# A change to a kernel

A Trainium2 kernel in raw Bass. Each change is traced through the code before it is run; then its result is given, and at the end why.

## The inputs

From the reference program:

~~~python
D_MODEL = 2048
BATCH = 1
SEQ = 256
DEPTH = 1
DEC_BATCH = 8
DEC_SEQ = 1
PAST_LEN = 2048
PAGE_SIZE = 128
N_QK_HEADS = 16
N_V_HEADS = 32
HEAD_K = 128
HEAD_V = 128
KEY_DIM = N_QK_HEADS * HEAD_K
VAL_DIM = N_V_HEADS * HEAD_V
QKV_DIM = 2 * KEY_DIM + VAL_DIM
QKV_CONV = 4
CHUNK = 64
SC_DIM = D_MODEL
SC_CONV = 3
D_FF = ((8 * D_MODEL // 3 + 255) // 256) * 256
PLE_DIM = 256
EPS = 1e-6
IN_SIZES = (KEY_DIM, KEY_DIM, VAL_DIM, VAL_DIM, N_V_HEADS, N_V_HEADS,
            SC_DIM, SC_DIM, SC_DIM, D_MODEL, D_MODEL)
IN_DIM = sum(IN_SIZES)
IN_SPLITS = tuple(int(s) for s in np.cumsum(IN_SIZES)[:-1])
kernel_name = "hybrid_gdn_shortconv_decode_step"
_drawn_inputs = setup_inputs
def setup_inputs(seed: int = 0) -> dict:
    key = jax.random.key(seed)
    ks = jax.random.split(key, 32)
    f32 = jnp.float32
    def nrm(k, shape, scale):
        return jax.random.normal(k, shape, f32) * scale
    def gain(k, shape):
        return 1.0 + 0.02 * jax.random.normal(k, shape, f32)
    return {
        "x_prompt": nrm(ks[0], (BATCH, SEQ, D_MODEL), 1.0),
        "x_sample": nrm(ks[1], (DEC_BATCH, DEC_SEQ, D_MODEL), 1.0),
        "state_gdn": nrm(ks[2], (DEPTH, DEC_BATCH, N_V_HEADS, HEAD_K, HEAD_V), 0.05),
        "state_qkv_conv": nrm(ks[3], (DEPTH, DEC_BATCH, QKV_CONV - 1, QKV_DIM), 1.0),
        "state_short_conv": nrm(ks[4], (DEPTH, DEC_BATCH, SC_CONV - 1, SC_DIM), 1.0),
        "p_prompt": nrm(ks[5], (DEPTH, BATCH, SEQ, PLE_DIM), 1.0),
        "p_sample": nrm(ks[6], (DEPTH, DEC_BATCH, DEC_SEQ, PLE_DIM), 1.0),
        "attn_norm": gain(ks[7], (DEPTH, D_MODEL)),
        "w_in": nrm(ks[8], (DEPTH, D_MODEL, IN_DIM), D_MODEL ** -0.5),
        "qkv_conv_w": nrm(ks[9], (DEPTH, QKV_CONV, QKV_DIM), QKV_CONV ** -0.5),
        "a_log": jnp.log(jax.random.uniform(ks[10], (DEPTH, N_V_HEADS), f32, 1.0, 16.0)),
        "dt_bias": nrm(ks[11], (DEPTH, N_V_HEADS), 0.1),
        "gdn_norm": gain(ks[12], (DEPTH, HEAD_V)),
        "w_gdn_out": nrm(ks[13], (DEPTH, VAL_DIM, D_MODEL), VAL_DIM ** -0.5),
        "sconv_w": nrm(ks[14], (DEPTH, SC_CONV, SC_DIM), SC_CONV ** -0.5),
        "w_sconv_out": nrm(ks[15], (DEPTH, SC_DIM, D_MODEL), SC_DIM ** -0.5),
        "w_o": nrm(ks[16], (DEPTH, D_MODEL, D_MODEL), D_MODEL ** -0.5),
        "ffn_norm": gain(ks[17], (DEPTH, D_MODEL)),
        "w_ffn_gate": nrm(ks[18], (DEPTH, D_MODEL, D_FF), D_MODEL ** -0.5),
        "w_ffn_up": nrm(ks[19], (DEPTH, D_MODEL, D_FF), D_MODEL ** -0.5),
        "w_ffn_down": nrm(ks[20], (DEPTH, D_FF, D_MODEL), D_FF ** -0.5),
        "ple_norm": gain(ks[21], (DEPTH, D_MODEL)),
        "w_ple_gate": nrm(ks[22], (DEPTH, D_MODEL, D_MODEL), D_MODEL ** -0.5),
        "w_ple_proj": nrm(ks[23], (DEPTH, PLE_DIM, D_MODEL), PLE_DIM ** -0.5),
        "final_norm": gain(ks[24], (D_MODEL,)),
    }
def setup_inputs(seed=0):
    import zlib
    import numpy as np
    out = dict(_drawn_inputs(seed))
    spreads = {}
    factors = {'gdn_norm': 8.0, 'ffn_norm': 4.616, 'ple_norm': 8.0, 'final_norm': 2.832}
    for name, (base, spread) in spreads.items():
        noise = np.random.default_rng([zlib.crc32(name.encode()), seed]).standard_normal(out[name].shape)
        drawn = base * np.exp(spread * noise) if base else spread * noise
        out[name] = __import__('jax').numpy.asarray(drawn.astype(out[name].dtype))
    for name, factor in factors.items():
        out[name] = (out[name] * factor).astype(out[name].dtype)
    return out
~~~

## The kernel

This version passes the check below. Parts that the changes do not touch are left out, as marked.

~~~python
from contextlib import ExitStack
import concourse.bass as bass
from concourse import mybir
F32 = mybir.dt.float32
F32R = mybir.dt.float32r
I8 = mybir.dt.int8
ALU = mybir.AluOpType
ACT = mybir.ActivationFunctionType
ds = bass.ds
P = 128
COLS = 256
KT = 4
# ... lines 13 to 15 left out
CH = 128
SB = 32
QC = 8
EPS = 1e-6
# ... lines 20 to 38 stand in the diff
        self.kind, self.arg, self.kt0, self.xready = kind, arg, kt0, xready
class Phase:
    def __init__(self, name, iters, pairs):
        self.name, self.iters, self.pairs = name, iters, pairs
        self.pieces = sum(len(q.kts) for q in pairs)
        assert iters == 1 or (self.pieces % RAW == 0 and len(pairs) % 2 == 0), name
def trunk(nc, I, O):
    D = I["w_in"].shape[1]
    T = I["x_prompt"].shape[1]
    NB = I["x_sample"].shape[0]
    N = T + NB
    DTL = D // P
    HV = I["state_gdn"].shape[2]
# ... lines 52 to 58 left out
    PD = I["w_ple_proj"].shape[1]
# ... lines 60 to 66 left out
    BLK = T // P
    NCH = T // CH
    assert NCH == 2 and NG == NPB == 8 and NB == 8
    base = (nc.sbuf_base + 63) // 64 * 64
# ... lines 71 to 85 left out
    xhi = new("xhi", [P, DTL, N], F32R)
    xlo = new("xlo", [P, DTL, N], F32R)
    below = new("below", [P, CH])
    unit = new("unit", [P, QC, SB])
    ident = new("ident", [P, P])
    ones = new("ones", [P, P])
    later = new("later", [P, CH])
    vec = new("vec", [P, 369])
# ... lines 94 to 99 left out
    o_all = new("o_all", [P, HV, N])
    yb = new("yb", [P, DTL, N])
# ... lines 102 to 142 left out
    sgB = at("sgB", [P, DTL, N], F32, regT + 4 * DTL * N)
# ... lines 144 to 159 left out
    prow = at("prow", [P, BLK + 1, PD], F32, regS)
    phi = at("phi", [P, PD // P, N], F32R, regS + 4096)
    plo = at("plo", [P, PD // P, N], F32R, regS + 8192)
    yrow = at("yrow", [P, BLK + 1, D], F32, regO + 4 * DTL * N)
    hT_d = nc.dram_tensor("h_scratch", [P, DTL * N], F32).ap()
# ... lines 165 to 169 left out
    with ctx:
        bank = [ctx.enter_context(nc.psum_tensor(f"bank{i}", [P, 512], F32)) for i in range(8)]
        def sem(name):
            return ctx.enter_context(nc.semaphore(name))
        raw_loaded = [sem(f"raw_loaded{i}") for i in range(RAW)]
        hi_ready, lo_ready, piece_used = sem("hi_ready"), sem("lo_ready"), sem("piece_used")
        pair_free = [sem("pair_free0"), sem("pair_free1")]
        xhi_ready, xlo_ready = sem("xhi_ready"), sem("xlo_ready")
        sq_ready, sum_ready, mean_ready, rstd_ready = sem("sq_ready"), sem("sum_ready"), sem("mean_ready"), sem("rstd_ready")
        act_self, dve_self, pool_self = sem("act_self"), sem("dve_self"), sem("pool_self")
        pool_passed, dve_passed = sem("pool_passed"), sem("dve_passed")
        ident_ready = sem("ident_ready")
        consts_ready, x_in, v_in, vec_turned, vec_ready = (sem(n) for n in ("consts_ready", "x_in", "v_in", "vec_turned", "vec_ready"))
        x_turned, h_copied, h_stored, col_in = (sem(n) for n in ("x_turned", "h_copied", "h_stored", "col_in"))
        soft_in, soft_ready, g_ready, rows_ready = (
            sem(n) for n in ("soft_in", "soft_ready", "g_ready", "rows_ready"))
        ea_ready, diag_ready, tok_turned, tok_ready = (sem(n) for n in ("ea_ready", "diag_ready", "tok_turned", "tok_ready"))
        z_scaled = sem("z_scaled")
        conv_done, silu_done = sem("conv_done"), sem("silu_done")
        sconv_done, yb_ready = sem("sconv_done"), sem("yb_ready")
        st_in = [sem("st_in0"), sem("st_in1")]
        st_turned, sc_in, sc_turned = sem("st_turned"), sem("sc_in"), sem("sc_turned")
        tails_turned, tails_staged, tails_stored = sem("tails_turned"), sem("tails_staged"), sem("tails_stored")
        sct_turned, sct_staged, sct_stored = sem("sct_turned"), sem("sct_staged"), sem("sct_stored")
        rows_left = sem("rows_left")
        g = {n: sem("g_" + n) for n in (
# ... lines 196 to 201 left out
        gate_scaled = sem("gate_scaled")
        s_in = [sem("s_in0"), sem("s_in1")]
        s_used, kq_ready, kq_sq, kq_sum, kq_rec, kq_root = (sem(n) for n in ("s_used", "kq_ready", "kq_sq", "kq_sum", "kq_rec", "kq_root"))
        kq_prod, kq_dot, d_ready, d_turned, d_rows, d_stored = (sem(n) for n in ("kq_prod", "kq_dot", "d_ready", "d_turned", "d_rows", "d_stored"))
        so_sq, so_sum, so_rec, so_root, so_done = (sem(n) for n in ("so_sq", "so_sum", "so_rec", "so_root", "so_done"))
        n_in = [sem("n_in0"), sem("n_in1")]
        n_scaled, n_done = sem("n_scaled"), sem("n_done")
        n_stored = [sem("n_stored0"), sem("n_stored1")]
        h_in = sem("h_in")
        fg_scaled, a_hi, a_ready = sem("fg_scaled"), sem("a_hi"), sem("a_ready")
        p_in, p_turned, pg_scaled, pg_done = sem("p_in"), sem("p_turned"), sem("pg_scaled"), sem("pg_done")
        y_ready, y_turned, y_copied, out_stored, states_shifted = (sem(n) for n in ("y_ready", "y_turned", "y_copied", "out_stored", "states_shifted"))
# ... lines 214 to 216 left out
        wo = I["w_o"].rearrange("o (k p) n -> p (o k) n", p=P)
# ... lines 218 to 225 left out
        XR = {n: i * DTL for i, n in enumerate(("attn", "yb", "o0", "o1", "mix", "ffn"))}
# ... lines 227 to 244 left out
        phases = [
# ... lines 246 to 260 left out
        for half in range(2):
            for part, lo_, n_ in (("r", 0, FP - NB), ("s", FP - NB, NB)):
                gx = lambda it, lo_=lo_, half=half: it * 2 + (half * FP + lo_)
                ax = lambda it, lo_=lo_: it * 2 + lo_
                name = f"ffn{half}{part}"
                phases.append(Phase(name, n_ // 2 if part == "s" else 1, sum([[
                    mk(wfg, lambda it, gx=gx, r=r: (gx(it) + r) * COLS, X, "fg", (ax, half, r), xr="ffn"),
                    mk(wfu, lambda it, gx=gx, r=r: (gx(it) + r) * COLS, X, "fu", (ax, half, r), xr="ffn")]
                    for r in range(2 if part == "s" else n_)], [])))
            phases.append(Phase(f"down{half}", 4, [mk(wfd, lambda it, n=n: (2 * it + n) * COLS, A, "addh", (lambda it, n=n: 2 * it + n),
                                                      kts=down, kt0=half * HALF, xr=f"act{half}") for n in range(2)]))
        phases.append(Phase("pproj", 1, [mk(wpp, lambda it, n=n: n * COLS, (phi, plo), "pp", const(n), kts=[PD // P], xr="ple_p") for n in range(NPB)]))
        phases.append(Phase("pgate_first", 1, [mk(wpg, lambda it, n=n: n * COLS, X, "pg", const(n), xr="ple") for n in range(2)]))
        phases.append(Phase("pgate", NPB // 2 - 2, [mk(wpg, lambda it, n=n: (2 * it + n) * COLS, X, "pg", (lambda it, n=n: 2 * it + n), xr="ple") for n in (2, 3)]))
        phases.append(Phase("pgate_last", 1, [mk(wpg, lambda it, n=n: n * COLS, X, "pg", const(n), xr="ple") for n in (NPB - 2, NPB - 1)]))
        pc = qc = 0
        for ph in phases:
            ph.p0, ph.q0 = pc, qc
            pc += ph.pieces * ph.iters
            qc += len(ph.pairs) * ph.iters
        PIECES = pc
# ... lines 282 to 299 stand in the diff
            return int(ph.name[5:]) - 1 if ph.name.startswith("group") else NG - 1 if ph.name == "last_group" else None
        def steps(table, ph, it, j):
            b = j - KTS if ph.name == "first" else j
            out = []
            for which, gr in (("prev", prev_of(ph, it)), ("cur", cur_of(ph, it))):
                if gr is not None:
                    at_b = table[which].get(b, ())
                    if ph.name == "first" and "first" in table:
# ... lines 308 to 313 stand in the diff
            n = ph.q0 + i
            eng.wait_ge(pair_free[n % 2], it * (len(ph.pairs) // 2) + (n // 2 + 1))
        def freed_all(eng, ph):
            n = ph.q0 + ph.iters * len(ph.pairs) - 1
            for m in (n - 1, n):
                eng.wait_ge(pair_free[m % 2], m // 2 + 1)
        PE_STEP = {"cur": {5: ("kk",), 10: ("nturn",), 11: ("qsum",), 15: ("qk",), 18: ("tails",), 19: ("vturn",),
                           26: ("pt",), 27: ("pt0",), 28: ("pe0",), 29: ("pf0",), 30: ("s1",), 31: ("ks",)},
                   "prev": {0: ("t1",), 1: ("pt1",), 2: ("pe1",), 3: ("pf1",), 4: ("o1",), 6: ("osum", "sct")},
# ... lines 323 to 331 left out
        NORM = {"first": 0, "ffn0r": 1, "pgate_first": 2}
        PREV = lambda ph: phases[phases.index(ph) - 1]
        def vcol(i):
            return vec[:, ds(i, 1)]
        block = ctx.enter_context(nc.Block())
        @block.sync
        def _(sp):
            for b in range(BLK):
                sp.dma_start(xrow[:, b, :], I["x_prompt"][0, b * P:(b + 1) * P, :]).then_inc(x_in, 16)
            sp.dma_start(xrow[0:NB, BLK, :], I["x_sample"][:, 0, :]).then_inc(x_in, 16)
            def body(ph, it):
                j = 0
                for q in ph.pairs:
                    kt = q.kt0
                    for n in q.kts:
                        p = ph.p0 + j
                        if p >= RAW:
                            sp.wait_ge(lo_ready, mul(it, ph.pieces, p - RAW + 1))
                        sp.dma_start(raw[:, p % RAW, 0:n, :], q.rows[:, kt:kt + n, ds(q.col(it), COLS)]).then_inc(raw_loaded[p % RAW], 16)
# ... lines 351 to 361 stand in the diff
                sp.dma_start(yo[0, b * P:(b + 1) * P, :], yrow[:, b, :]).then_inc(out_stored, 16)
            sp.wait_ge(y_copied, DTL // 4 * (BLK + 1))
            sp.dma_start(O["y_sample"][:, 0, :], yrow[0:NB, BLK, :]).then_inc(out_stored, 16)
            sp.wait_ge(out_stored, 16 * (BLK + 1))
            sp.wait_ge(h_stored, 16)
            sp.wait_ge(d_stored, 32)
            sp.wait_ge(g["stored"], 16 * NG)
            sp.wait_ge(tails_stored, 16 * 6 * NG)
            sp.wait_ge(sct_stored, 32 * NG)
            sp.wait_ge(states_shifted, 32)
            for i in range(2):
                sp.wait_ge(n_stored[i], 16 * NB)
        @block.gpsimd
        def _(pool):
            mine = Count(pool_self)
            pool.sem_inc(rows_left, 1)
            mine.inc(pool.memset(ident[:, :], 0.0))
# ... lines 379 to 401 left out
            pool.dma_start(hT_d, hpro[:, :, :].rearrange("p k t -> p (k t)")).then_inc(h_stored, 16)
# ... lines 403 to 501 left out
            pool.wait_ge(tails_stored, 16 * 6 * NG)
            pool.wait_ge(sct_stored, 32 * NG)
            def first_pass(b, c):
# ... lines 505 to 511 stand in the diff
                    first_pass(b, c)
            pool.wait_ge(d_rows, 1)
# ... lines 514 to 521 stand in the diff
                pool.dma_start(sD[:, s, :, :].rearrange("p j v -> p (j v)"),
                               drows[2 * b2 + s, c, :].partition_broadcast(P)).then_inc(n_in[s], 16)
            def store(c, b2, s):
                pool.wait_ge(n_done, b2 * 2 + (8 * c + s + 1))
                pool.sem_inc(pool_passed, 1)
                pool.dma_start(O["gdn_s"][0, 2 * b2 + s, 16 * c:16 * c + 16, :, :].rearrange("h k v -> k h v"), sS[:, s, :, :]).then_inc(n_stored[s], 16)
# ... lines 528 to 542 stand in the diff
            pool.dma_start(prow[0:NB, 2, :], I["p_sample"][0, :, 0, :]).then_inc(p_in, 16)
        @block.tensor
        def _(pe):
            pe.sem_inc(sc_turned, 1)
# ... lines 547 to 549 left out
            def norm_sums(n, tiles=range(DTL)):
                for kt in tiles:
                    pe.wait_ge(sq_ready, DTL * n + kt + 1)
                    src = sqr if n == 0 else sqh
                    m = mm(bank[4][:, 0:N], ones[:, :], src[:, kt, :], kt == 0, kt == DTL - 1)
                if tiles[-1] == DTL - 1:
                    m.then_inc(sum_ready, 1)
            def gdn(slot, gr):
# ... lines 558 to 654 left out
                elif slot == "o1":
# ... lines 656 to 660 left out
                    m.then_inc(g["o1"], 1)
# ... lines 662 to 666 left out
                elif slot == "sct":
                    pe.wait_ge(sconv_done, gr + 1)
                    pe.wait_ge(g["kcopied"], min(gr + 2, NG))
                    for t in range(2):
                        m = pe.transpose(B[6][0:10, t * P:(t + 1) * P], tail[:, 8 + t, 0:10], ident[:, :])
                    m.then_inc(sct_turned, 1)
# ... lines 673 to 678 stand in the diff
                    n = 0
                    for q in (Gc, prep[0:32, 3, :], prep[0:32, 5, :], prep[0:32, 6, :]):
                        for c in range(NCH):
                            src = q[:, c * CH:(c + 1) * CH]
                            pe.transpose(bank[7][:, n * 32:(n + 1) * 32], src, ident[0:32, 0:32])
# ... lines 684 to 686 left out
                elif ph.name == "sb" and j == 1:
                    pe.wait_ge(kq_sq, 1)
                    mm(bank[5][:, 0:256], ones[:, :], sq2[:, 0, :, :].rearrange("p a b -> p (a b)")).then_inc(kq_sum, 1)
                elif ph.name == "sb" and j == 4:
                    pe.wait_ge(kq_prod, 1)
                    mm(bank[6][:, 0:HK * NB], ones[:, :], sq2[:, 0, 0:HK, :].rearrange("p a b -> p (a b)")).then_inc(kq_dot, 1)
                elif ph.name == "gates":
# ... lines 694 to 726 left out
            def body(ph, it):
                j = 0
                for qi, q in enumerate(ph.pairs):
                    n = ph.q0 + qi
                    par = n % 2
                    if n >= 2:
                        pe.wait_ge(pair_free[par], it * (len(ph.pairs) // 2) + n // 2)
                    turn_states(q, ph, it, par)
                    kt, last = 0, sum(q.kts) - 1
                    for m_ in q.kts:
                        if q.rhs[0] is ahi:
                            pe.wait_ge(a_ready, FP * int(q.xready[3:]) + (kt + m_ + 1) // 2)
                        else:
                            pe.wait_ge(xlo_ready, XR[q.xready] + kt + m_)
                        pe.wait_ge(lo_ready, piece(ph, it, j))
                        sl = (ph.p0 + j) % SPLIT
                        for t in range(q.tiles):
                            for k in range(m_):
                                out = bank[2 * par + t][:, 0:N]
                                w = (whi[:, sl, k, t * P:(t + 1) * P], wlo[:, sl, k, t * P:(t + 1) * P])
                                mm(out, w[0], q.rhs[0][:, kt + k, :], kt + k == 0, False)
                                mm(out, w[0], q.rhs[1][:, kt + k, :], False, False)
                                m = mm(out, w[1], q.rhs[0][:, kt + k, :], False, kt + k == last)
                        m.then_inc(piece_used, 1)
                        kt += m_
                        extra(ph, it, j)
                        j += 1
            def work(when, ph, it):
                if when == "body":
                    return body(ph, it)
                if ph.name == "first":
                    pe.wait_ge(ident_ready, 1)
                    pe.wait_ge(v_in, 16 * 8)
                    for i in range(3):
                        r = 113 if i == 2 else P
                        m = pe.transpose(bank[i][:, 0:r], vrow[0:r, i, :], ident[0:r, 0:r])
                    m.then_inc(vec_turned, 1)
                    pe.wait_ge(vec_ready, 1)
                    pe.wait_ge(x_in, 16 * (BLK + 1))
                    for kt in range(DTL):
                        if kt >= 8:
                            pe.wait_ge(h_copied, kt - 7)
# ... lines 769 to 781 stand in the diff
            for b in range(BLK + 1):
                r = P if b < BLK else NB
                for k4 in range(DTL // 4):
# ... lines 785 to 787 left out
                    for k in range(4):
                        m = pe.transpose(bank[n % 4][0:r, k * P:(k + 1) * P], h[:, 4 * k4 + k, b * P:b * P + r], ident[:, :])
# ... lines 790 to 792 left out
        def _(act):
# ... lines 794 to 805 left out
            def split(n, at_, cnt):
                act.wait_ge(raw_loaded[at_ % RAW], n)
                if at_ >= SPLIT:
                    act.wait_ge(piece_used, cnt - SPLIT)
# ... lines 810 to 829 stand in the diff
                    act.wait_ge(silu_done, 4 * gr + 2)
                    act.activation(QK[:, 1, :].rearrange("p (b t) -> p b t", b=2), sqk[:, 0:2, 0:T], ACT.Square).then_inc(g["qsq"], 1)
                elif slot == "qroot":
# ... lines 833 to 836 left out
                    act.activation(QK[:, 1, :], QK[:, 1, :], ACT.Exp, scale=-0.5).then_inc(g["qroot"], 1)
                    act.wait_ge(g["klog"], gr + 1)
                    act.activation(klen[:, :, :], klen[:, :, :], ACT.Exp, scale=0.5).then_inc(g["klen"], 1)
# ... lines 840 to 843 left out
                elif slot == "kcopy":
# ... lines 845 to 849 left out
                    act.activation(kTok[:, :, :, :].rearrange("p a b c -> p (a b c)"), bank[6][:, :], ACT.Copy).then_inc(g["kcopied"], 1)
                elif slot == "ncopy":
                    act.wait_ge(g["nturned"], gr + 1)
                    act.activation(Nn[:, 0, :], bank[5][:, :], ACT.Copy)
                    act.activation(Nn[:, 1, :], bank[6][:, :], ACT.Copy).then_inc(g["ncopied"], 1)
# ... lines 855 to 861 left out
                elif slot == "vcopy":
# ... lines 863 to 865 left out
                    for c in range(NCH):
                        for j in range(2):
                            m = act.activation(vTok[:, c, 2 * j:2 * j + 2, :].rearrange("p b c -> p (b c)"), bank[6 + c][:, 2 * j * P:(2 * j + 2) * P], ACT.Copy,
                                               scale=klen[:, c, j:j + 1])
                    m.then_inc(g["vcopied"], 1)
                elif slot in ("t0c", "f0c"):
                    act.wait_ge(g[{"t0c": "t0", "f0c": "pe0"}[slot]], gr + 1)
                    act.activation(cs[:, 0, :], bank[6][:, :], ACT.Copy).then_inc(g[slot], 1)
                elif slot in ("t1c", "f1c"):
                    act.wait_ge(g[{"t1c": "t1", "f1c": "pe1"}[slot]], gr + 1)
                    act.activation(cs[:, 1, :], bank[5][:, :], ACT.Copy).then_inc(g[slot], 1)
                elif slot == "s1c":
                    act.wait_ge(g["s1"], gr + 1)
                    act.wait_ge(rows_left, gr + 1)
                    act.activation(S[:, :, :].rearrange("p a b -> p (a b)"), bank[5][:, :], ACT.Copy).then_inc(g["s1c"], 1)
                    act.activation(vTok[:, 0, :, :].rearrange("p b c -> p (b c)"), bank[6][:, :], ACT.Copy)
                    act.activation(PT[:, 0, :], bank[6][:, :], ACT.Square)
                elif slot == "osq":
                    act.wait_ge(g["o1"], gr + 1)
                    act.activation(vTok[:, 1, :, :].rearrange("p b c -> p (b c)"), bank[7][:, :], ACT.Copy)
                    act.activation(PT[:, 1, :], bank[7][:, :], ACT.Square).then_inc(g["osq"], 1)
                elif slot == "oroot":
                    act.wait_ge(g["osum"], gr + 1)
                    act.activation(PT[:, 0, :], bank[4][:, :], ACT.Ln, scale=1.0 / P, bias=eps[:, :])
                    act.activation(PT[:, 1, :], bank[7][:, :], ACT.Ln, scale=1.0 / P, bias=eps[:, :]).then_inc(g["olog"], 1)
                    act.wait_ge(g["olog"], gr + 1)
                    act.activation(PT[:, :, :], PT[:, :, :], ACT.Exp, scale=-0.5).then_inc(g["oroot"], 1)
                elif slot == "sct":
                    act.wait_ge(sct_turned, gr + 2)
                    act.wait_ge(rows_left, gr + 1)
                    act.activation(stg2[0:10, :, :].rearrange("p a b -> p (a b)")[:, 0:COLS], bank[6][0:10, 0:2 * P], ACT.Copy).then_inc(sct_staged, 1)
            def evac(q, ph, it, qi):
# ... lines 898 to 900 left out
                free = lambda m: m.then_inc(pair_free[par], 1)
                if q.kind == "ab":
# ... lines 903 to 916 left out
                    for c in range(NCH):
                        m = act.activation(prep[R, 6, c * CH:(c + 1) * CH], Gc[:, c * CH:(c + 1) * CH], ACT.Exp,
                                           scale=-1.0, bias=Gc[:, (c + 1) * CH - 1:(c + 1) * CH])
# ... lines 920 to 959 left out
                elif q.kind == "fu":
                    ax, half, r = q.arg
                    freed(act, ph, it, qi)
                    for t in range(2):
                        m = act.activation(ahi[:, ds((ax(it) + r) * 2 + t, 1), :], et[:, 2 + t, :].unsqueeze(1), ACT.Copy)
                    m.then_inc(a_hi, 1)
                elif q.kind == "pp":
                    act.wait_ge(piece_used, piece(ph, it, qi))
                    for t in range(2):
                        m = act.activation(pp[:, 2 * q.arg(it) + t, :], bk[t][:, 0:N], ACT.Copy)
# ... lines 970 to 972 left out
                    for t in range(2):
                        m = act.activation(et[:, t, :], bk[t][:, 0:N], ACT.Sigmoid)
                    m.then_inc(pg_done, 1)
# ... lines 976 to 981 stand in the diff
                    elif j == 6:
                        freed(act, ph, it, 0)
                    squares(h, sqh, range(2 * j, 2 * j + 2))
# ... lines 985 to 989 left out
                elif ph.name == "sb" and j == 0:
                    act.wait_ge(g["o"], NG + 1)
                    act.activation(sq2[:, 0, :, :], smp[:, 0:2 * HK, :], ACT.Square).then_inc(kq_sq, 1)
                elif ph.name == "sb" and j == 2:
                    act.wait_ge(kq_rec, 1)
                    act.activation(sq2[:, 1, :, :], sq2[:, 1, :, :], ACT.Sqrt).then_inc(kq_root, 1)
                elif ph.name == "yb0" and j == 2:
                    act.wait_ge(d_turned, 1)
                    act.activation(dTs[:, :, :].rearrange("p a b -> p (a b)"), bank[5][:, 0:2 * P], ACT.Copy).then_inc(d_rows, 1)
                    act.activation(so[:, 3, :, :], so[:, 2, :, :], ACT.Square).then_inc(so_sq, 1)
                elif ph.name == "yb0" and j == 5:
                    act.wait_ge(so_rec, 1)
                    act.activation(so[:, 4, :, :], so[:, 4, :, :], ACT.Sqrt).then_inc(so_root, 1)
                elif ph.name in ("ffn0s", "ffn1s") and j % 8 in (2, 3, 4, 5):
# ... lines 1004 to 1006 left out
                    for i in range(4 * quarter, 4 * quarter + 4):
                        m = act.activation(sS[:, s, i, :], sS[:, s, i, :], ACT.Copy,
                                           scale=bc[:, ds(it * 2 + (s + 1), 1), 16 * c + i:16 * c + i + 1].rearrange("p a b -> p (a b)"))
# ... lines 1010 to 1013 left out
            def work(when, ph, it):
                if when == "body":
                    j, late = 0, None
                    for qi, q in enumerate(ph.pairs):
                        for n in range(len(q.kts)):
# ... lines 1019 to 1023 left out
                            if late is not None and n == 1:
# ... lines 1025 to 1033 left out
                if name == "first":
                    act.wait_ge(vec_ready, 1)
                    for kt in range(DTL):
                        act.wait_ge(h_copied, kt + 1)
                        act.activation(xhi[:, kt, :], hpro[:, kt, :], ACT.Copy, scale=vec[:, 304 + kt:305 + kt]).then_inc(xhi_ready, 1)
                    for p in range(AHEAD):
                        split(16, p, p + 1)
# ... lines 1041 to 1071 stand in the diff
            act.wait_ge(mean_ready, 4)
            act.activation(rstd[:, :], rstd[:, :], ACT.Sqrt).then_inc(rstd_ready, 1)
            n = 0
            for b in range(BLK + 1):
                r = P if b < BLK else NB
                for k4 in range(DTL // 4):
                    act.wait_ge(y_turned, n + 1)
                    act.activation(yrow[0:r, b, k4 * 512:(k4 + 1) * 512], bank[n % 4][0:r, :], ACT.Copy).then_inc(y_copied, 1)
                    n += 1
        @block.vector
# ... lines 1082 to 1089 stand in the diff
                dve.tensor_tensor(wlo[:, at_ % SPLIT, :, :], raw[:, at_ % RAW, :, :], f32(whi[:, at_ % SPLIT, :, :]),
# ... lines 1091 to 1097 stand in the diff
                def copy(kt):
                    dve.wait_ge(x_turned, kt + 1)
                    dve.tensor_copy(hpro[:, kt, :], bank[kt % 8][:, 0:N]).then_inc(h_copied, 1)
                if psum:
                    copy(0)
                for kt in range(DTL):
                    if psum and kt + 1 < DTL:
                        copy(kt + 1)
                    dve.wait_ge(xhi_ready, xr + kt + 1)
                    dve.scalar_tensor_tensor(out=xlo[:, kt, :], in0=(hpro if psum else h)[:, kt, :],
                                             scalar=vec[:, gain + kt:gain + kt + 1], in1=f32(xhi[:, kt, :]),
                                             op0=ALU.mult, op1=ALU.subtract).then_inc(xlo_ready, 1)
            def plain_split(xr, src, n=DTL, dst=(xhi, xlo)):
# ... lines 1111 to 1116 stand in the diff
                mine.settle(dve)
                dve.reciprocal(rstd[:, :], rstd[:, :]).then_inc(mean_ready, 1)
                dve.wait_ge(rstd_ready, n + 1)
# ... lines 1120 to 1122 left out
            def gdn(slot, gr):
# ... lines 1124 to 1126 left out
                if slot == "exponents":
# ... lines 1128 to 1131 left out
                    for c in range(NCH):
                        for i, s in enumerate(heads):
                            m = dve.scalar_tensor_tensor(out=E[:, c, s], in0=Gv[:, i, c, :], scalar=col(tok, 0, c, hd(i)),
                                                         in1=later[:, :], op0=ALU.subtract, op1=ALU.add)
# ... lines 1136 to 1201 left out
                elif slot == "s2":
                    dve.wait_ge(g["o1"], gr + 1)
# ... lines 1204 to 1233 left out
            def evac(q, ph, it, qi, j):
# ... lines 1235 to 1237 left out
                free = lambda m: m.then_inc(pair_free[par], 1)
                dve.wait_ge(piece_used, piece(ph, it, j - 1)) if q.kind != "pp" else None
                B = [b[:, 0:N] for b in bk]
                if q.kind == "ab":
                    R = slice(0, 32)
                    free(dve.tensor_tensor(prep[0:64, 0, :], bk[0][0:64, 0:N], rstd[0:64, :], ALU.mult))
                    dve.wait_ge(pair_free[0], 1)
# ... lines 1245 to 1271 left out
                elif q.kind == "qkv":
# ... lines 1273 to 1290 left out
                    dve.wait_ge(pair_free[par], it * (len(ph.pairs) // 2) + (n // 2 + 1))
                    conv(0, 4, lambda j_, t: first_tile + (64 * j_ + t), conv_done)
                elif q.kind == "sc":
# ... lines 1294 to 1297 left out
                    dve.wait_ge(pair_free[par], it * (len(ph.pairs) // 2) + (n // 2 + 1))
# ... lines 1299 to 1302 left out
                elif q.kind == "sh":
# ... lines 1304 to 1313 left out
                    dve.wait_ge(pair_free[par], it * (len(ph.pairs) // 2) + (n // 2 + 1))
# ... lines 1315 to 1347 left out
                elif q.kind == "yb":
                    for t in range(2):
                        row = sgB[:, ds(q.arg(it) * 2 + t, 1), :].rearrange("p a b -> p (a b)")
                        m = dve.tensor_tensor(row, row, B[t], ALU.mult)
                    free(m)
                elif q.kind == "ya":
# ... lines 1354 to 1358 left out
                    for t in range(2):
                        row = sgB[:, ds(q.arg(it) * 2 + t, 1), :].rearrange("p a b -> p (a b)")
                        m = dve.tensor_tensor(row, row, B[t], ALU.add)
# ... lines 1362 to 1368 stand in the diff
                    free(m)
                elif q.kind == "fu":
                    ax, half, r = q.arg
# ... lines 1372 to 1376 left out
                    for t in range(2):
                        m = dve.tensor_tensor(alo[:, ds((ax(it) + r) * 2 + t, 1), :], et[:, 2 + t, :].unsqueeze(1),
                                              f32(ahi[:, ds((ax(it) + r) * 2 + t, 1), :]), ALU.subtract)
                    m.then_inc(a_ready, 1)
# ... lines 1381 to 1386 stand in the diff
                    dve.tensor_copy(tok[:, 0, :, :], tv(0))
                    dve.tensor_copy(tok[:, 1, :, :], tv(1))
                    dve.tensor_scalar(tok[:, 2, :, :], tv(1), -1.0, None, ALU.mult)
# ... lines 1390 to 1399 left out
                elif ph.name == "sb" and j == 1:
# ... lines 1401 to 1412 left out
                elif ph.name == "yb0" and j == 1:
                    dve.wait_ge(s_used, 2 * NB)
# ... lines 1415 to 1431 left out
                elif ph.name == "yb0" and j == 6:
# ... lines 1433 to 1437 left out
                    dve.tensor_tensor(o, o, so[:, 2, :, :].rearrange("p b h -> p h b"), ALU.mult).then_inc(so_done, 1)
# ... lines 1439 to 1447 left out
            def work(when, ph, it):
                if when == "body":
                    j = 0
                    for qi, q in enumerate(ph.pairs):
                        for _ in q.kts:
                            split_ahead(ph, it, j)
                            extra(ph, it, j)
                            j += 1
                        evac(q, ph, it, qi, j)
                    return
                name = ph.name
                if name == "first":
                    dve.wait_ge(vec_turned, 1)
                    dve.tensor_copy(vec[:, 0:P], bank[0][:, 0:P])
                    dve.tensor_copy(vec[:, P:2 * P], bank[1][:, 0:P])
                    dve.tensor_copy(vec[:, 2 * P:369], bank[2][:, 0:113]).then_inc(vec_ready, 1)
                    dve.wait_ge(vec_ready, 1)
                    norm_split(0, 304, True)
# ... lines 1466 to 1484 stand in the diff
                                         op0=ALU.mult, op1=ALU.mult).then_inc(y_ready, 1)
_INS = ["x_prompt", "x_sample", "state_gdn", "state_qkv_conv", "state_short_conv", "p_prompt", "p_sample",
        "attn_norm", "w_in", "qkv_conv_w", "a_log", "dt_bias", "gdn_norm", "w_gdn_out", "sconv_w", "w_sconv_out",
        "w_o", "ffn_norm", "w_ffn_gate", "w_ffn_up", "w_ffn_down", "ple_norm", "w_ple_gate", "w_ple_proj", "final_norm"]
def kernel(**inputs):
# ... lines 1490 to 1494 left out
    for name in _INS:
        a = np.ascontiguousarray(inputs[name])
        arrays[f"in_{name}"] = a
        I[name] = nc.dram_tensor(f"in_{name}", a.shape, mybir.dt.from_np(a.dtype), kind="ExternalInput").ap()
    one, T, D = inputs["x_prompt"].shape
    depth, NB, HV, DK, DV = inputs["state_gdn"].shape
# ... lines 1501 to 1508 left out
~~~

## The check

Each version is built for the chip and then run in the instruction-level simulator with its race detector on. The run must end, and the outputs must be finite and agree with the reference within bounds. A version can fail by a data race, a semaphore race, a deadlock, NaN or inf, wrong values, a read of memory that it has not written, or a refusal by the build. The simulator fills memory that was never written with NaN and refuses most reads of bytes that still belong to an earlier tile. The race detector takes semaphore waits and drains, with what follows from them, as order. Queue order serves between TensorE's matmuls and transposes, except in the row-tile case below; on another engine it does not order a compute instruction's write after an earlier compute instruction's read, whatever the distance. It also counts as data races, when nothing orders them, two engines on one PSUM bank and 32-partition quadrant, reads included; two matmuls from different row tiles of one tiling mode into one bank and quadrant; and two Pool instructions in which different Q7 cores both read or both write the same 16 partitions, the cores being counted from each operand's start partition. A wait on an engine's compute instruction covers its earlier compute instructions. Most reads of SBUF or PSUM bytes last written under another tensor's name are refused, padding included.

## Change 1, to the kernel above

~~~diff
--- before.py
+++ after.py
@@ -20,19 +20,13 @@
 MASKED = -1.0e30
 class Count:
     def __init__(self, sem):
-        self.sem, self.base, self.k, self.it, self.per = sem, 0, 0, None, 0
-    def enter(self, it, per):
-        self.base, self.k, self.it, self.per = self.base + self.k, 0, it, per
-    def leave(self, iters):
-        assert self.k == self.per, f"{self.k} increments in the body, not {self.per}"
-        self.base, self.k, self.it = self.base + self.per * iters, 0, None
+        self.sem, self.k = sem, 0
     def inc(self, ins):
         ins.then_inc(self.sem, 1)
         self.k += 1
         return ins
     def settle(self, eng):
-        v = self.base + self.k
-        eng.wait_ge(self.sem, v if self.it is None else self.it * self.per + v)
+        eng.wait_ge(self.sem, self.k)
 class Pair:
     def __init__(self, rows, col, kts, rhs, tiles=2, kind="", arg=0, kt0=0, xready=None):
         self.rows, self.col, self.kts, self.rhs, self.tiles = rows, col, kts, rhs, tiles
@@ -282,18 +276,11 @@
         by = {ph.name: ph for ph in phases}
         def mul(it, n, c):
             return it * n + c
-        def walk(eng, work, counts=(), per=None):
+        def walk(eng, work):
             for ph in phases:
                 work("before", ph, 0)
-                if ph.iters == 1:
-                    work("body", ph, 0)
-                else:
-                    with eng.Fori(0, ph.iters) as it:
-                        for c in counts:
-                            c.enter(it, per[ph.name])
-                        work("body", ph, it)
-                    for c in counts:
-                        c.leave(ph.iters)
+                for it in range(ph.iters):
+                    work("body", ph, it)
         def cur_of(ph, it):
             return 0 if ph.name == "first" else int(ph.name[5:]) if ph.name.startswith("group") else None
         def prev_of(ph, it):
@@ -308,6 +295,14 @@
                         at_b = table["first"].get(b, tuple(s for s in at_b if not any(s in v for v in table["first"].values())))
                     out += [(s, gr) for s in at_b]
             return out
+        MAKES = {"gates": "yb0", "yb1": "ya0", "ya0": "ya1", "ya1": "wo", "wo": "ffn0r", "down1": "pgate_first"}
+        XKEY = {"yb0": "yb", "ya0": "o0", "ya1": "o1", "wo": "mix", "ffn0r": "ffn", "pgate_first": "ple"}
+        GAIN = {"ffn0r": 320, "pgate_first": 336}
+        XSRC = {"yb0": lambda kt: yb[:, kt, :], "ya0": lambda kt: o_all[:, kt, :], "ya1": lambda kt: o_all[:, DTL + kt, :],
+                "wo": lambda kt: sgB[:, kt, :], "ffn0r": lambda kt: h[:, kt, :], "pgate_first": lambda kt: h[:, kt, :]}
+        def makes(ph, it, j):
+            i = j - (ph.pieces - 3)
+            return (MAKES[ph.name], i) if ph.name in MAKES and it == ph.iters - 1 and i >= 0 else (None, 0)
         def piece(ph, it, j):
             return it * ph.pieces + (ph.p0 + j + 1)
         def freed(eng, ph, it, i):
@@ -351,11 +346,8 @@
                         kt += n
                         j += 1
             for ph in phases:
-                if ph.iters == 1:
-                    body(ph, 0)
-                else:
-                    with sp.Fori(0, ph.iters) as it:
-                        body(ph, it)
+                for it in range(ph.iters):
+                    body(ph, it)
             yo = O["y_prompt"]
             for b in range(BLK):
                 sp.wait_ge(y_copied, DTL // 4 * (b + 1))
@@ -505,7 +497,7 @@
                 pool.dma_start(chunkS[:, c, :, :], I["state_gdn"][0, b, 16 * c:16 * c + 16, :, :].rearrange("h k v -> k h v")).then_inc(s_in[c], 16)
             first_pass(0, 0)
             first_pass(0, 1)
-            with pool.Fori(1, NB) as b:
+            for b in range(1, NB):
                 for c in range(2):
                     pool.wait_ge(s_used, 2 * b + c - 1)
                     pool.sem_inc(pool_passed, 1)
@@ -514,8 +506,11 @@
             for i in range(2):
                 pool.dma_start(dT_d[P * i:P * i + P, :], dTs[:, i, :]).then_inc(d_stored, 16)
             pool.wait_ge(d_stored, 32)
-            pool.wait_ge(xlo_ready, XR["mix"] + DTL)
-            pool.dma_start(h[:, :, :].rearrange("p k t -> p (k t)"), hT_d).then_inc(h_in, 16)
+            for q in range(4):
+                n = by["ya1"].q0 + 2 * q + 1
+                for m in (n - 1, n):
+                    pool.wait_ge(pair_free[m % 2], m // 2 + 1)
+                pool.dma_start(h[:, 4 * q:4 * q + 4, :].rearrange("p k t -> p (k t)"), hT_d[:, 4 * q * N:(4 * q + 4) * N]).then_inc(h_in, 16)
             drows = dT_d.rearrange("(b c j) v -> b c (j v)", b=NB, c=2)
             def load(c, b2, s):
                 pool.dma_start(sS[:, s, :, :], I["state_gdn"][0, 2 * b2 + s, 16 * c:16 * c + 16, :, :].rearrange("h k v -> k h v")).then_inc(n_in[s], 16)
@@ -528,15 +523,18 @@
                 pool.wait_ge(n_stored[s], b2 * 16 + (16 * 4 * c + 16))
                 pool.sem_inc(pool_passed, 1)
             for s in range(2):
+                pool.wait_ge(piece_used, by["wo"].p0 + 12 + 8 * s)
                 load(0, 0, s)
             for c in range(2):
-                with pool.Fori(0, NB // 2 - 1) as b2:
+                for b2 in range(NB // 2 - 1):
                     for s in range(2):
                         store(c, b2, s)
                         load(c, b2 + 1, s)
                 for s in range(2):
                     store(c, NB // 2 - 1, s)
-                    if c == 0:
+                if c == 0:
+                    for s in range(2):
+                        pool.wait_ge(piece_used, by["down0"].p0 + 20 + 16 * s)
                         load(1, 0, s)
             pool.dma_start(prow[:, 0, :], I["p_prompt"][0, 0, 0:P, :]).then_inc(p_in, 16)
             pool.dma_start(prow[:, 1, :], I["p_prompt"][0, 0, P:2 * P, :]).then_inc(p_in, 16)
@@ -673,6 +671,13 @@
             def extra(ph, it, j):
                 for step, gr in steps(PE_STEP, ph, it, j):
                     gdn(step, gr)
+                if ph.name == "down1" and j == 24:
+                    pe.wait_ge(p_in, 16 * (BLK + 1))
+                    for k in range(PD // P):
+                        for b in range(BLK):
+                            pe.transpose(bank[5 + k][:, b * P:(b + 1) * P], prow[:, b, k * P:(k + 1) * P], ident[:, :])
+                        m = pe.transpose(bank[5 + k][:, T:N], prow[0:NB, BLK, k * P:(k + 1) * P], ident[0:NB, 0:NB])
+                    m.then_inc(p_turned, 1)
                 if ph.name == "first" and j == 9:
                     pe.wait_ge(rows_ready, 1)
                     pe.wait_ge(diag_ready, 1)
@@ -769,13 +774,6 @@
                         for b in range(BLK):
                             pe.transpose(bank[kt % 8][:, b * P:(b + 1) * P], xrow[:, b, kt * P:(kt + 1) * P], ident[:, :])
                         pe.transpose(bank[kt % 8][:, T:N], xrow[0:NB, BLK, kt * P:(kt + 1) * P], ident[0:NB, 0:NB]).then_inc(x_turned, 1)
-                elif ph.name == "pproj":
-                    pe.wait_ge(p_in, 16 * (BLK + 1))
-                    for k in range(PD // P):
-                        for b in range(BLK):
-                            pe.transpose(bank[5 + k][:, b * P:(b + 1) * P], prow[:, b, k * P:(k + 1) * P], ident[:, :])
-                        m = pe.transpose(bank[5 + k][:, T:N], prow[0:NB, BLK, k * P:(k + 1) * P], ident[0:NB, 0:NB])
-                    m.then_inc(p_turned, 1)
             walk(pe, work)
             norm_sums(3, range(DTL - 2, DTL))
             n = 0
@@ -810,20 +808,29 @@
                 act.activation(whi[:, at_ % SPLIT, :, :], raw[:, at_ % RAW, :, :], ACT.Copy).then_inc(hi_ready, 1)
             def split_ahead(ph, it, j):
                 at_ = ph.p0 + j + AHEAD
-                if ph.iters == 1 and at_ >= PIECES:
+                if ph is phases[-1] and at_ >= PIECES:
                     return
                 split(it * (ph.pieces // RAW * 16) + 16 * (at_ // RAW + 1), at_, it * ph.pieces + at_ + 1)
             def squares(src, dst, tiles):
                 for kt in tiles:
                     act.activation(dst[:, kt, :], src[:, kt, :], ACT.Square).then_inc(sq_ready, 1)
-            def scaled_hi(gain):
-                for kt in range(DTL):
-                    act.activation(xhi[:, kt, :], h[:, kt, :], ACT.Copy, scale=vec[:, gain + kt:gain + kt + 1]).then_inc(xhi_ready, 1)
-            def plain_split(src, p0=None):
-                for kt in range(DTL):
-                    if p0 is not None and kt % KT == 0:
-                        act.wait_ge(piece_used, p0 - 3 + kt // KT)
-                    act.activation(xhi[:, kt, :], src(kt), ACT.Copy).then_inc(xhi_ready, 1)
+            def hi_group(name, i):
+                made_by = {v: k for k, v in MAKES.items()}[name]
+                if name == "yb0" and i == 0:
+                    freed_all(act, by["sb"])
+                elif name == "ya0" and i == 0:
+                    act.wait_ge(so_done, 1)
+                elif name in ("wo", "ffn0r", "pgate_first"):
+                    n = by[made_by].q0 + 2 * i + 1
+                    for m in (n - 1, n):
+                        act.wait_ge(pair_free[m % 2], m // 2 + 1)
+                if made_by == "down1":
+                    act.wait_ge(piece_used, by["down1"].p0)
+                else:
+                    act.wait_ge(piece_used, by[name].p0 - 3 + i)
+                for kt in range(KT * i, KT * i + KT):
+                    scale = {"scale": vec[:, GAIN[name] + kt:GAIN[name] + kt + 1]} if name in GAIN else {}
+                    act.activation(xhi[:, kt, :], XSRC[name](kt), ACT.Copy, **scale).then_inc(xhi_ready, 1)
             def gdn(slot, gr):
                 flat = lambda v: v.rearrange("p c t -> p (c t)")
                 if slot == "qsq":
@@ -976,6 +983,13 @@
             def extra(ph, it, j):
                 for step, gr in steps(ACT_STEP, ph, it, j):
                     gdn(step, gr)
+                name, i = makes(ph, it, j)
+                if name:
+                    hi_group(name, i)
+                if ph.name == "down1" and j == 25:
+                    act.wait_ge(p_turned, 1)
+                    for k in range(PD // P):
+                        act.activation(phi[:, k, :], bank[5 + k][:, 0:N], ACT.Copy).then_inc(xhi_ready, 1)
                 if ph.name == "pgate_last" and j < 7:
                     if j == 0:
                         freed_all(act, by["pgate"])
@@ -1041,31 +1055,10 @@
                 elif name == "gates":
                     act.wait_ge(kq_dot, 1)
                     act.wait_ge(kq_ready, 1)
-                elif name == "yb0":
-                    freed_all(act, by["sb"])
-                    plain_split(lambda kt: yb[:, kt, :], ph.p0)
-                elif name == "ya0":
-                    act.wait_ge(so_done, 1)
-                    plain_split(lambda kt: o_all[:, kt, :], ph.p0)
-                elif name == "ya1":
-                    plain_split(lambda kt: o_all[:, DTL + kt, :], ph.p0)
-                elif name == "wo":
-                    act.wait_ge(piece_used, ph.p0)
-                    freed_all(act, by["ya1"])
-                    plain_split(lambda kt: sgB[:, kt, :])
-                elif name == "ffn0r":
-                    act.wait_ge(piece_used, ph.p0)
-                    freed_all(act, by["wo"])
-                    scaled_hi(320)
+                elif name in XKEY:
+                    hi_group(name, 3)
                 elif name == "ffn1r":
                     act.wait_ge(piece_used, ph.p0)
-                elif name == "pproj":
-                    act.wait_ge(p_turned, 1)
-                    for k in range(PD // P):
-                        act.activation(phi[:, k, :], bank[5 + k][:, 0:N], ACT.Copy).then_inc(xhi_ready, 1)
-                elif name == "pgate_first":
-                    freed_all(act, by["down1"])
-                    scaled_hi(336)
             walk(act, work)
             freed_all(act, by["pgate_last"])
             squares(h, sqh, range(DTL - 2, DTL))
@@ -1082,8 +1075,6 @@
         def _(dve):
             mine = Count(dve_self)
             dve.sem_inc(g["o"], 1)
-            dve_per = {"gates": 0, "yb1": 0, "ya0": 2, "ya1": 2, "wo": 0,
-                       "ffn0s": 2, "ffn1s": 2, "down0": 0, "down1": 0, "pgate": 2}
             f32 = lambda v: v.bitcast(F32)
             def split(at_, cnt):
                 dve.wait_ge(hi_ready, cnt)
@@ -1091,7 +1082,7 @@
                                   ALU.subtract).then_inc(lo_ready, 1)
             def split_ahead(ph, it, j):
                 at_ = ph.p0 + j + AHEAD
-                if ph.iters == 1 and at_ >= PIECES:
+                if ph is phases[-1] and at_ >= PIECES:
                     return
                 split(at_, it * ph.pieces + at_ + 1)
             def norm_split(xr, gain, psum=False):
@@ -1111,6 +1102,15 @@
                 for kt in range(n):
                     dve.wait_ge(xhi_ready, xr + kt + 1)
                     dve.tensor_tensor(dst[1][:, kt, :], src(kt), f32(dst[0][:, kt, :]), ALU.subtract).then_inc(xlo_ready, 1)
+            def lo_group(name, i):
+                for kt in range(KT * i, KT * i + KT):
+                    dve.wait_ge(xhi_ready, XR[XKEY[name]] + kt + 1)
+                    if name in GAIN:
+                        m = dve.scalar_tensor_tensor(out=xlo[:, kt, :], in0=h[:, kt, :], scalar=vec[:, GAIN[name] + kt:GAIN[name] + kt + 1],
+                                                     in1=f32(xhi[:, kt, :]), op0=ALU.mult, op1=ALU.subtract)
+                    else:
+                        m = dve.tensor_tensor(xlo[:, kt, :], XSRC[name](kt), f32(xhi[:, kt, :]), ALU.subtract)
+                    m.then_inc(xlo_ready, 1)
             def norm_mean(n):
                 dve.wait_ge(sum_ready, n + 1)
                 mine.inc(dve.tensor_scalar(rstd[:, :], bank[4][:, 0:N], 1.0 / D, EPS, ALU.mult, ALU.add))
@@ -1362,7 +1362,7 @@
                     free(m)
                 elif q.kind == "addh":
                     if ph.name == "wo":
-                        dve.wait_ge(h_in, 16)
+                        dve.wait_ge(h_in, 16 * 4)
                     for t in range(2):
                         row = h[:, ds(q.arg(it) * 2 + t, 1), :].rearrange("p a b -> p (a b)")
                         m = dve.tensor_tensor(row, row, B[t], ALU.add)
@@ -1381,6 +1381,11 @@
             def extra(ph, it, j):
                 for step, gr in steps(DVE_STEP, ph, it, j):
                     gdn(step, gr)
+                name, i = makes(ph, it, j)
+                if name:
+                    lo_group(name, i)
+                if ph.name == "down1" and j == 25:
+                    plain_split(XR["ple_p"], lambda k: bank[5 + k][:, 0:N], PD // P, (phi, plo))
                 if ph.name == "first" and j == 9:
                     dve.wait_ge(tok_turned, 1)
                     tv = lambda n: bank[7][:, n * 64:(n + 1) * 64].rearrange("p (c h) -> p c h", c=2)
@@ -1466,19 +1471,9 @@
                     for p in range(AHEAD):
                         split(p, p + 1)
                     dve.wait_ge(consts_ready, 1)
-                elif name in ("yb0", "ya0", "ya1", "wo"):
-                    src = {"yb0": lambda kt: yb[:, kt, :], "ya0": lambda kt: o_all[:, kt, :],
-                           "ya1": lambda kt: o_all[:, DTL + kt, :], "wo": lambda kt: sgB[:, kt, :]}[name]
-                    if name == "yb0":
-                        freed_all(dve, by["gates"])
-                    plain_split(XR[{"yb0": "yb", "ya0": "o0", "ya1": "o1", "wo": "mix"}[name]], src)
-                elif name == "ffn0r":
-                    norm_split(XR["ffn"], 320)
-                elif name == "pproj":
-                    plain_split(XR["ple_p"], lambda k: bank[5 + k][:, 0:N], PD // P, (phi, plo))
-                elif name == "pgate_first":
-                    norm_split(XR["ple"], 336)
-            walk(dve, work, (mine,), dve_per)
+                elif name in XKEY:
+                    lo_group(name, 3)
+            walk(dve, work)
             norm_mean(3)
             for kt in range(DTL):
                 dve.scalar_tensor_tensor(out=h[:, kt, :], in0=h[:, kt, :], scalar=vec[:, 352 + kt:353 + kt], in1=rstd[:, :],
~~~

### Trace

1. Hunks, in order.
 - `Count` loses `enter`/`leave`; `settle` waits on `self.k`.
 - `walk` and SP's loop become Python loops.
 - `MAKES`, `XKEY`, `GAIN`, `XSRC`, `makes` are new.
 - Pool: plain loops; `h` is reloaded in four DMAs behind `pair_free`; `load(0,0,s)` and `load(1,0,s)` get `piece_used` waits.
 - PE: the `prow` transposes into banks 5 and 6 move from before `pproj` to `ph.name == "down1" and j == 24`.
 - ACT: `hi_group` replaces `plain_split`/`scaled_hi`; `phi` is written at `down1`, `j == 25`.
 - DVE: `lo_group` is new; `plo` is written at `down1`, `j == 25`; `h_in` is awaited at 64.
 - `split_ahead` now returns early only for the last phase.

2. `Count`. With Python loops every `inc` is traced separately, so `k` is the true total at each `settle`. The old formula `it * per + base + k` gives the same number. Closed.

3. `split_ahead`. `at_ = ph.p0 + j + AHEAD` excludes `it`; the count `it * ph.pieces + at_ + 1` includes it. Only `pgate_last` can run past `PIECES` on this test, and it is `phases[-1]`. Closed as far as printed lines go, `AHEAD` being left out.

4. Early splits: does ACT overwrite an `xhi` tile that PE still reads? For `ya0` → `ya1` the pieces per iteration are 8, so `makes` gives i = 0, 1, 2 at j = 5, 6, 7 of the last iteration. Group i writes tiles 4i..4i+3 after `piece_used >= by[name].p0 - 3 + i`. For i = 0 this counts the first piece of the last pair, the last reader of tiles 0..3. For i = 3 (in "before") it is p0, the whole phase. DVE writes `xlo` only after `xhi_ready` of that tile, which follows the ACT wait. The overwrite is ordered.

5. Are the sources finished? For `wo`, group i waits for `ya1` pairs 2i and 2i+1, whose `free(m)` follows the add into `sgB` tiles 4i..4i+3. Group 2 needs pairs 4 and 5 while pairs 6 and 7 run, and group 3 needs 6 and 7 after the body. No cycle, because DVE evacuates pair 7 before its "before" work for `wo`. The same holds for `ffn0r` over `wo`. `ya0` keeps `so_done`, raised in `yb0`.

6. The `h` reload. Part q waits for `ya1` pairs 2q and 2q+1, then fills `h` tiles 4q..4q+3 from columns 4qN to (4q+4)N: the shapes match, and four DMAs give 64, the value DVE awaits. The address of `h` and the left-out `ya` lines decide whether those bytes are free; `sgB` begins 4·DTL·N after `regT`, which fits `h` at `regT` below it, but this is not printed. The Trainium skill's DMA page says only the full increment shows that data landed; the total of 64 is full for all four.

7. Pool loads. `load(0,0,s)` waits for `wo.p0 + 12 + 8s`, which implies all `mix` tiles were split, the former condition. `load(1,0,s)` waits for `down0.p0 + 20` and `+ 36`; with the count of step 8 `down0` has at least 48 pieces, so both are reachable, and `down0` does not need that load. No hang from these.

8. The moved `prow` work: is `j == 24` ever reached in `down1`? `Phase("down1", 4, [... kts=down ...] for n in range(2))` has two pairs per iteration. D_FF = (16384 // 3 + 255) // 256 · 256 = 5632, i.e. 44 tiles, 22 per half. With `KT = 4`, 22 tiles make at least six pieces per pair and 12 per iteration. The list `down` is left out, but even two tiles per piece would give 22 per iteration.

9. `body` on PE sets `j = 0` at its start, and so does DVE's `work`; ACT has `j, late = 0, None`. `walk` calls `work("body", ph, it)` once per `it`, so unrolling does not make j run on over iterations. It starts again at 0 and stays below 24 in each of the four trips. The new lines test `j == 24` and `j == 25`, so none executes. They would fit a j counted over the whole phase, while `makes` in the same diff uses j per iteration with `it == ph.iters - 1`. Were `down` cut so finely that j reached 25, the missing test on `it` would make the block run four times and raise `xhi_ready` by 8 instead of 2. Neither reading gives the right count.

10. Consequence. The old "before pproj" blocks are deleted on PE, ACT and DVE. Nothing then increments `p_turned`, and `phi`/`plo` are unwritten. PE in `pproj` has rhs `(phi, plo)` and waits `xlo_ready >= XR["ple_p"] + 2`. The numeric values of `ple_p` and `ple` are left out; the old order suggests 96 and 98.

11. With those values, run the last `down1` trip. ACT groups 0, 1, 2 raise `xhi_ready` from 96 to 108. DVE `lo_group("pgate_first", 2)` at the last j asks for 98 + kt + 1 with kt = 8..11, i.e. 107..110. At kt = 10 it needs 109. ACT raises beyond 108 only in group 3, which waits for `down1` pair 7 to be freed. DVE frees pair 7 in `evac` after the last extra, the one it is stuck in. That is a cycle.

12. With the other order (`ple` = 96, `ple_p` = 112), PE at `pproj` needs `xlo_ready` 114. DVE has reached only 108, and group 3 comes before `pgate_first`, where ACT and DVE cannot complete past `pproj`'s evacuations. PE also stops here.

13. Ranking. The riskiest memory change, the reload of `h` in parts, fits the pair order but rests on an unprinted address. The dead conditions `j == 24` and `j == 25` hit every schedule: two increments of each split counter are missing and waits near the end of `down1` or in `pproj` cannot be met. The unwritten `phi` is not read, because the waits stop PE first. The expected result is a hang.

Verdict before the run: it deadlocks (chance of passing: 4 in 100).

### Result

The version read memory that it had not written, or went out of bounds.

~~~text
RuntimeError: Attempt to read data for sbuf tensor phi_117 (id: 74) accessed memory that's potentially conflicting with
  - sD_111 (line 67, 
~~~

## Trying a fix

Steps 9 and 10 found it. The message, cut after `sD_111 (line 67, `, is `pproj` reading unwritten `phi` over `sD` bytes. Likely `ple_p` is 96: `lo_group("pgate_first", ...)` lifts `xlo_ready` past 98, so PE reads before the expected hang. The three tests need a count over the whole phase.

~~~diff
--- before.py
+++ after.py
@@ -672,5 +672,5 @@
                 for step, gr in steps(PE_STEP, ph, it, j):
                     gdn(step, gr)
-                if ph.name == "down1" and j == 24:
+                if ph.name == "down1" and it * ph.pieces + j == 24:
                     pe.wait_ge(p_in, 16 * (BLK + 1))
                     for k in range(PD // P):
@@ -987,5 +987,5 @@
                 if name:
                     hi_group(name, i)
-                if ph.name == "down1" and j == 25:
+                if ph.name == "down1" and it * ph.pieces + j == 25:
                     act.wait_ge(p_turned, 1)
                     for k in range(PD // P):
@@ -1385,5 +1385,5 @@
                 if name:
                     lo_group(name, i)
-                if ph.name == "down1" and j == 25:
+                if ph.name == "down1" and it * ph.pieces + j == 25:
                     plain_split(XR["ple_p"], lambda k: bank[5 + k][:, 0:N], PD // P, (phi, plo))
                 if ph.name == "first" and j == 9:
~~~

Each block now runs exactly once, at pieces 24 and 25 of the phase, before the `pgate_first` groups raise the same counters. `p_in` follows the last `n_done`, so `sD` is finished, and PE reaches piece 24 without needing ACT's block. The risks are left-out lines: the order of `ple_p` and `ple`, other tensors sharing bytes with `phi` or `plo` during `down1`, and a fault near the end that the early stop hid. A pass is more likely than not. Chance of passing: 77 in 100.

The patched version passed the check.

The pass confirms that the three count tests together give `pproj` written operands; no hunk was tested alone, and the patched version was not run on a chip. It cures the fault and keeps the move of the `prow` work into `down1`, giving up no overlap that the change sought. The base 96 and the number of pieces rest on left-out lines and are not shown by the pass. No other printed place has the same slip.

## Why change 1 failed

A wait on a shared counter protects data only while its count cannot be reached without the increments of the producer of that data. Before the change, the blocks ahead of `pproj` wrote `phi` and `plo` and raised the counters before `pgate_first` did, so PE's wait meant what it should.

A chip (not run) would be harmed: `pproj` would multiply stale bytes, and by the code DVE never gets past its wait for 109, if `ple` starts at 98.

The trace in hindsight. Steps 8 to 10 found the real fault, the dead tests and the unwritten `phi`. Step 11 went wrong: it traced ACT and DVE into a true cycle but never put the value reached by `xlo_ready`, 106, against PE's wait. PE is not held by the cycle yet: its first `pproj` pair needs `pair_free` of the pair two before, which DVE freed before its last trip's second pair, and `split_ahead` runs before `extra`.

Step 12's alternative order, `ple` at 96, is ruled out by the removed code: `pproj` split first, then `pgate_first`, on counters that only rise. With `ple_p` at 112 the old version would have hung. Step 13's "The unwritten `phi` is not read, because the waits stop PE first" is therefore false, and it turned the right cause into the wrong verdict, a deadlock. The partial reload of `h`, ranked there as the riskiest memory change, stands unchanged in the patched version.

To carry over. When work is moved into a phase that runs several iterations, check whether the index it tests restarts per iteration. If a producer drops out, test every consumer's wait on a shared counter against the increments other producers still make, before calling it a hang.
